# A change to a kernel

A Trainium2 kernel in Tile for eight cores. Each change is traced through the code before it is run; then its result is given, and at the end why.

## The inputs

From the reference program:

~~~python
D_MODEL = 1024
BATCH = 1
SEQ = 512
DEPTH = 1
CHUNK = 64
N_META = 16
LEAD = CHUNK - N_META
Q_BLOCK = 128
FOX_HEADS = 8
FOX_HEAD_DIM = 64
FOX_WIDTH = FOX_HEADS * FOX_HEAD_DIM
GDN_HEADS = 8
GDN_KEY_DIM = 128
GDN_VAL_DIM = 128
GDN_K_WIDTH = GDN_HEADS * GDN_KEY_DIM
GDN_V_WIDTH = GDN_HEADS * GDN_VAL_DIM
GDN_CONV_CH = 2 * GDN_K_WIDTH + GDN_V_WIDTH
CONV_WIDTH = 4
D_FF = ((8 * D_MODEL + 3 * 256 - 1) // (3 * 256)) * 256
IN_SPLIT_SIZES = (FOX_WIDTH, FOX_WIDTH, FOX_WIDTH, FOX_HEADS,
                  GDN_K_WIDTH, GDN_K_WIDTH, GDN_V_WIDTH,
                  GDN_HEADS, GDN_HEADS, GDN_V_WIDTH,
                  D_MODEL, D_MODEL)
IN_WIDTH = sum(IN_SPLIT_SIZES)
ALPHA = (2.0 * DEPTH) ** 0.25
BETA = (8.0 * DEPTH) ** -0.25
LN_EPS = 1e-5
NORM_EPS = 1e-6
kernel_name = 'hybrid_fox_gdn_deepnorm_block'
_drawn_inputs = setup_float32
def setup_float32(seed: int = 0) -> dict:
    key = jax.random.key(0)
    ks = jax.random.split(key, 20)
    def nrm(k, shape, scale):
        return jax.random.normal(k, shape, jnp.float32) * scale
    dt = jnp.exp(jax.random.uniform(ks[8], (DEPTH, GDN_HEADS), jnp.float32,
                                    minval=float(np.log(1e-3)), maxval=float(np.log(1e-1))))
    return {
        'x': nrm(ks[0], (BATCH, SEQ, D_MODEL), 1.0),
        'meta_tokens': nrm(ks[1], (N_META, D_MODEL), 1.0),
        'ln_in_g': 1.0 + nrm(ks[2], (D_MODEL,), 0.02),
        'ln_in_b': nrm(ks[3], (D_MODEL,), 0.02),
        'w_in': nrm(ks[4], (DEPTH, D_MODEL, IN_WIDTH), D_MODEL ** -0.5),
        'b_f': 3.0 + nrm(ks[5], (DEPTH, FOX_HEADS), 0.1),
        'conv_w': nrm(ks[6], (DEPTH, CONV_WIDTH, GDN_CONV_CH), CONV_WIDTH ** -0.5),
        'a_log': jnp.log(jax.random.uniform(ks[7], (DEPTH, GDN_HEADS), jnp.float32, minval=1.0, maxval=16.0)),
        'dt_bias': dt + jnp.log(-jnp.expm1(-dt)),
        'gdn_norm_w': 1.0 + nrm(ks[9], (DEPTH, GDN_VAL_DIM), 0.02),
        'w_out_a': nrm(ks[10], (DEPTH, FOX_WIDTH, D_MODEL), FOX_WIDTH ** -0.5),
        'w_out_b': nrm(ks[11], (DEPTH, GDN_V_WIDTH, D_MODEL), GDN_V_WIDTH ** -0.5),
        'w_o': nrm(ks[12], (DEPTH, D_MODEL, D_MODEL), D_MODEL ** -0.5 * BETA),
        'ln1_g': 1.0 + nrm(ks[13], (DEPTH, D_MODEL), 0.02),
        'ln1_b': nrm(ks[14], (DEPTH, D_MODEL), 0.02),
        'w_gate': nrm(ks[15], (DEPTH, D_MODEL, D_FF), D_MODEL ** -0.5),
        'w_up': nrm(ks[16], (DEPTH, D_MODEL, D_FF), D_MODEL ** -0.5),
        'w_down': nrm(ks[17], (DEPTH, D_FF, D_MODEL), D_FF ** -0.5 * BETA),
        'ln2_g': 1.0 + nrm(ks[18], (DEPTH, D_MODEL), 0.02),
        'ln2_b': nrm(ks[19], (DEPTH, D_MODEL), 0.02),
    }
def setup_float32(seed=0):
    import zlib
    import numpy as np
    out = dict(_drawn_inputs(seed))
    spreads = {}
    factors = {'b_f': 64.0,
     'gdn_norm_w': 24.609,
     'ln1_b': 2.744,
     'ln2_g': 24.606,
     'ln2_b': 24.093,
     'w_out_a': 5.759}
    for name, (base, spread) in spreads.items():
        noise = np.random.default_rng([zlib.crc32(name.encode()), seed]).standard_normal(out[name].shape)
        drawn = base * np.exp(spread * noise) if base else spread * noise
        out[name] = __import__('jax').numpy.asarray(drawn.astype(out[name].dtype))
    for name, factor in factors.items():
        out[name] = (out[name] * factor).astype(out[name].dtype)
    return out
def setup_inputs():
    return {k: jnp.asarray(v).astype(jnp.bfloat16) for k, v in setup_float32(0).items()}
~~~

## The kernel

This version passes the check below. Parts that the changes do not touch are left out, as marked.

~~~python
import numpy as np
import ml_dtypes
import concourse.bass as bass
from concourse import mybir
BF = mybir.dt.bfloat16
F32 = mybir.dt.float32
AF = mybir.ActivationFunctionType
OP = mybir.AluOpType
AX = mybir.AxisListType
ALPHA = 2.0 ** 0.25
LN_EPS = 1e-5
NORM_EPS = 1e-6
D = 1024
DFF = 2816
COL = dict(qa=0, ka=512, va=1024, fa=1536, gb=1544, ab=4616, bb=4624, zb=4632, ga=5656, gbt=6680)
GROUPS = [(0, 3, 112, 384), (3, 5, 384, 640)]
FB = [(0, 128), (128, 128), (256, 96)]
C8 = ("core_a", "core_b", "hbm")
def input_shard_spec():
    return {"w_gate": (None, None, C8), "w_up": (None, None, C8), "w_down": (None, C8, None)}
def _consts():
    p = np.arange(128)
    ident = np.eye(128)
    lstrict = (p[:, None] > p[None, :]).astype(np.float64)
    j = p[:, None]
    i = p[None, :]
    m_d = ((i > j) & (i // 16 == j // 16)).astype(np.float64)
    m_o = ((i > j) & (i // 16 != j // 16)).astype(np.float64)
    neg = np.where(i > j, -1e30, 0.0)
    ones = np.ones((128, 128))
    uext = (p[:, None] <= np.arange(640)[None, :]).astype(np.float64)
    return np.concatenate([ident, lstrict, m_d, m_o, neg, ones, uext], axis=1)
def kernel(tc, ins, outs):
    nc = tc.nc
    out = outs[0]
    G8 = [list(range(8))]
    v, s, pe, gp, sy = nc.vector, nc.scalar, nc.tensor, nc.gpsimd, nc.sync
    w_in = ins["w_in"][0]
    cst_np = _consts()
    cst_d = nc.inline_tensor(cst_np.astype(ml_dtypes.bfloat16), name="cst_d")
    a2 = np.kron(np.ones((2, 2)), np.eye(64)) / 2
    a4 = np.kron(np.ones((4, 4)), np.eye(32)) / 4
    avg_np = np.concatenate([a2, -a2, a4, -a4], axis=1)
    avg_d = nc.inline_tensor(avg_np.astype(np.float32), name="avg_d")
    import contextlib
    es = contextlib.ExitStack()
    with es:
        cp = es.enter_context(tc.tile_pool(name="cp", bufs=1))
        sp = es.enter_context(tc.tile_pool(name="sp", bufs=1))
        pp = es.enter_context(tc.tile_pool(name="pp", bufs=2, space=bass.MemoryType.PSUM))
        pb = es.enter_context(tc.tile_pool(name="pb", bufs=1, space=bass.MemoryType.PSUM))
        def S(name, shape, dt=BF, bufs=None, tag=None):
            return sp.tile(shape, dt, name=name, tag=tag or name, **({} if bufs is None else dict(bufs=bufs)))
        def PS(shape, dt=F32, q="M"):
            return pp.tile(shape, dt, name="ps" + q, tag=q)
        xt = [S(f"x{c}", [128, 1024]) for c in range(5)]
        cst = cp.tile([128, cst_np.shape[1]], BF, name="cst")
        hnT = S("hnT", [128, 8, 640])
        nhalf = cp.tile([128, 8], F32, name="nhalf")
        idpad = cp.tile([128, 512], BF, name="idpad")
        v.memset(idpad[:, 128:512], 0.0)
        v.memset(xt[0][96:112, :], 0.0)
        v.memset(nhalf[:], -0.5)
        v.memset(hnT[:, :, 0:112], 0.0)
        def loadx(eng, c):
            eng.dma_start(out=xt[c][:], in_=ins["x"][0, 128 * (c - 1):128 * c, :])
        s.dma_start(out=xt[0][112:128, :], in_=ins["meta_tokens"][:, :])
        loadx(sy, 1)
        s.dma_start(out=cst[:, 0:128], in_=cst_d[:, 0:128])
        loadx(sy, 2)
        loadx(s, 3)
        loadx(sy, 4)
        dummy = S("dummy", [128, 1], F32)
        s.activation(out=dummy[:], in_=nhalf[:, 0:1], func=AF.Exp)
        rows = cp.tile([28, 128], BF, name="rows")
        for n, nm in enumerate(("ln_in_g", "ln_in_b")):
            gp.dma_start(out=rows[8 * n:8 * n + 8, :], in_=ins[nm][:].rearrange("(k p) -> k p", p=128))
        ident = cst[:, 0:128]
        lstrict = cst[:, 128:256]
        m_d = cst[:, 256:384]
        m_o = cst[:, 384:512]
        negm = cst[:, 512:640]
        ones = cst[:, 640:768]
        uext = cst[:, 768:1408]
        def warm(n, w=384):
            pw = pb.tile([128, 1024], F32, name="pw", tag="big")
            for _ in range(n):
                pe.matmul(pw[:, 0:w], idpad[:, 128:256], idpad[:, 128:128 + w], start=True, stop=True)
        warm(26)
        pid_sy = sy.partition_id()
        for jj in range(3):
            sy.dma_start(out=rows[16 + 4 * jj:20 + 4 * jj, :],
                         in_=ins["conv_w"][0, :, 1024 * jj:1024 * jj + 1024][:, bass.ds(pid_sy * 128, 128)])
        wfab = cp.tile([128, 8, 3], BF, name="wfab")
        par = cp.tile([128, 3], BF, name="par")
        wqkv = cp.tile([128, 8, 384], BF, name="wqkv")
        def wslice(col, width, pid):
            return w_in[:, COL[col]:COL[col] + 8 * width][:, bass.ds(pid * width, width)].rearrange("(k p) c -> p k c", p=128)
        def load_qkv(jj):
            sy.dma_start(out=wqkv[:, :, 128 * jj:128 * jj + 128],
                         in_=w_in[:, 1544 + 1024 * jj:2568 + 1024 * jj][:, bass.ds(pid_sy * 128, 128)].rearrange("(k p) c -> p k c", p=128))
# ... lines 102 to 105 left out
        for n, nm in enumerate(("b_f", "dt_bias", "a_log")):
            sy.dma_start(out=par[:, n:n + 1], in_=ins[nm][:, bass.ds(pid_sy, 1)].partition_broadcast(128).rearrange("p a b -> p (a b)"))
        load_qkv(2)
        load_qkv(0)
        sy.dma_start(out=cst[:, 128:768], in_=cst_d[:, 128:768])
        sy.dma_start(out=cst[:, 768:1408], in_=cst_d[:, 768:1408])
        wvz = cp.tile([128, 8, 192], BF, name="wvz")
        sy.dma_start(out=wvz[:, :, 64:192], in_=wslice("zb", 128, pid_sy))
        sy.dma_start(out=wvz[:, :, 0:64], in_=wslice("va", 64, pid_sy))
        wqk = cp.tile([128, 8, 128], BF, name="wqk")
        sy.dma_start(out=wqk[:, :, 0:64], in_=wslice("qa", 64, pid_sy))
        sy.dma_start(out=wqk[:, :, 64:128], in_=wslice("ka", 64, pid_sy))
        gnw = cp.tile([128, 128], BF, name="gnw")
        sy.dma_start(out=gnw[:], in_=ins["gdn_norm_w"][0:1, :].partition_broadcast(128).rearrange("p a b -> p (a b)"))
        def wchunk(nm, view, shape, tag=None, bufs=1):
            t = cp.tile([128] + list(shape), BF, name="w_" + nm, tag=tag or "w_" + nm, bufs=bufs)
            sy.dma_start(out=t[:], in_=view)
            return t
        def rowsw(ap, r0, n):
            return ap[r0:r0 + n * 128, :].rearrange("(k p) c -> p k c", p=128)
        def gate_chunk(n):
            return wchunk(f"g{n}", w_in[:, COL["ga"] + 512 * n:COL["ga"] + 512 * n + 512].rearrange("(k p) c -> p k c", p=128), (8, 512), tag="wgate", bufs=2)
        wgate = [gate_chunk(0), gate_chunk(1)]
        woa = wchunk("oa", rowsw(ins["w_out_a"][0], 0, 4), (4, 1024))
        wob = cp.tile([128, 8, 1024], BF, name="wob", tag="wob")
        for n in range(2):
            sy.dma_start(out=wob[:, 4 * n:4 * n + 4, :], in_=rowsw(ins["w_out_b"][0], 512 * n, 4))
        wo = [wchunk(f"o{n}", rowsw(ins["w_o"][0], 512 * n, 4), (4, 1024)) for n in range(2)]
        wgu = cp.tile([128, 8, 704], BF, name="wgu")
        sy.dma_start(out=wgu[:, :, 0:352], in_=ins["w_gate"][0].rearrange("(k p) c -> p k c", p=128))
        sy.dma_start(out=wgu[:, :, 352:704], in_=ins["w_up"][0].rearrange("(k p) c -> p k c", p=128))
        wd = cp.tile([128, 3, 1024], BF, name="wd")
        sy.dma_start(out=wd[:, 0:2, :], in_=ins["w_down"][0][0:256, :].rearrange("(k p) c -> p k c", p=128))
        sy.dma_start(out=wd[0:96, 2, :], in_=ins["w_down"][0][256:352, :])
        ln1g = cp.tile([128, 512], BF, name="ln1g")
        for h in range(2):
            sy.dma_start(out=ln1g[64 * h:64 * h + 64, :],
                         in_=ins["ln1_g"][0:1, 512 * h:512 * h + 512].partition_broadcast(64).rearrange("p a b -> p (a b)"))
        b1row = cp.tile([1, 1024], BF, name="b1row")
        sy.dma_start(out=b1row[:], in_=ins["ln1_b"][0:1, :])
        avg = cp.tile([128, 512], F32, name="avg")
        sy.dma_start(out=avg[:], in_=avg_d[:, :])
        ln2g = cp.tile([128, 256], BF, name="ln2g")
        ln2b = cp.tile([128, 256], BF, name="ln2b")
        for t, nm in ((ln2g, "ln2_g"), (ln2b, "ln2_b")):
            for h in range(4):
                sy.dma_start(out=t[32 * h:32 * h + 32, :],
                             in_=ins[nm][0:1, 256 * h:256 * h + 256].partition_broadcast(32).rearrange("p a b -> p (a b)"))
        wgate += [gate_chunk(2), gate_chunk(3)]
        psr = PS([128, 28], BF)
        pe.transpose(psr[:, 0:28], rows[:], ident[0:28, 0:28])
        rc = cp.tile([128, 28], F32, name="rc")
        v.tensor_copy(out=rc[:], in_=psr[:, 0:28])
        mvs = [S(f"mv{c}", [128, 5], F32) for c in range(5)]
        def stats(c):
            r0 = 96 if c == 0 else 0
            m = mvs[c][r0:128, :]
            x = xt[c][r0:128, :]
            if c == 3:
                junk = S("junk", [128, 1024], tag="V3")
                s.activation(out=junk[:], in_=x, func=AF.Copy, scale=-1.0 / 1024.0, accum_out=m[:, 4:5])
                s.activation(out=junk[:], in_=x, func=AF.Square, bias=m[:, 4:5], accum_out=m[:, 1:2])
                return
            st = S(f"st{c}", [128, 2, 6], F32)
            for hh in range(2):
                v.bn_stats(out=st[r0:128, hh, :], in_=x[:, 512 * hh:512 * hh + 512])
            v.bn_aggr(out=m[:, 0:2], in_=st[r0:128].rearrange("p a b -> p (a b)"))
            v.tensor_scalar(out=m[:, 2:3], in0=m[:, 1:2], scalar1=LN_EPS, scalar2=None, op0=OP.add)
            return gp.tensor_tensor(out=m[:, 3:4], in0=m[:, 2:3], in1=nhalf[r0:128, 0:1], op=OP.pow)
        def norm(c):
            r0 = 96 if c == 0 else 0
            m = mvs[c][r0:128, :]
            x = xt[c][r0:128, :]
            if c == 3:
                s.activation(out=x, in_=x, func=AF.Identity, scale=m[:, 3:4], bias=m[:, 1:2])
            else:
                v.tensor_scalar(out=x, in0=x, scalar1=m[:, 0:1], scalar2=m[:, 3:4], op0=OP.subtract, op1=OP.mult)
        def to_feature_major(gi, k):
            t0, t1, c0, c1 = GROUPS[gi]
            pst = PS([128, 384], BF, q="ABM"[k % 3])
            for c in range(t0, t1):
                r0 = 96 if c == 0 else 0
                pe.transpose(pst[:, 128 * (c - t0) + r0:128 * (c - t0) + 128], xt[c][r0:128, 128 * k:128 * k + 128], ident[r0:128, r0:128])
            src = pst[:, c0 - 128 * t0:c1 - 128 * t0]
            if k % 2 == gi:
                s.activation(out=hnT[:, k, c0:c1], in_=src, func=AF.Identity, scale=rc[:, k:k + 1], bias=rc[:, 8 + k:9 + k])
            else:
                v.tensor_scalar(out=hnT[:, k, c0:c1], in0=src, scalar1=rc[:, k:k + 1], scalar2=rc[:, 8 + k:9 + k], op0=OP.mult, op1=OP.add)
        ET = mybir.EngineType
        with tc.manual_schedule(engines={ET.DVE, ET.Activation, ET.Pool}):
            stats(0)
            stats(1)
            stats(2)
            stats(3)
            m = mvs[3]
            norm(0)
            norm(1)
            v.tensor_scalar(out=m[:, 2:3], in0=m[:, 1:2], scalar1=1.0 / 1024.0, scalar2=LN_EPS, op0=OP.mult, op1=OP.add)
            gp.tensor_tensor(out=m[:, 3:4], in0=m[:, 2:3], in1=nhalf[:, 0:1], op=OP.pow)
            norm(2)
            last_pow = stats(4).ins
            v.tensor_tensor(out=m[:, 1:2], in0=m[:, 4:5], in1=m[:, 3:4], op=OP.mult)
            norm(3)
            for k in range(4):
                to_feature_major(0, k)
            norm(4)
            for k in range(4, 8):
                to_feature_major(0, k)
            for k in range(8):
                to_feature_major(1, k)
        diag = [[cp.tile([128, 128], BF, name=f"dg{jj}{i}") for i in range(4)] for jj in range(3)]
        for jj in (1, 2, 0):
            for i in range(4):
                v.tensor_scalar(out=diag[jj][i][:], in0=ident, scalar1=rc[:, 16 + 4 * jj + i:17 + 4 * jj + i], scalar2=None, op0=OP.mult)
        parf = cp.tile([128, 3], F32, name="parf")
        v.tensor_copy(out=parf[:], in_=par[:])
        nea = cp.tile([128, 1], F32, name="nea")
        s.activation(out=nea[:], in_=parf[:, 2:3], func=AF.Exp)
        v.tensor_scalar(out=nea[:], in0=nea[:], scalar1=-1.0, scalar2=None, op0=OP.mult)
        gw = cp.tile([128, 128], F32, name="gw")
        gp.tensor_scalar(out=gw[:], in0=gnw[:], scalar1=0.5, scalar2=None, op0=OP.mult)
        psf = PS([128, 5, 3])
        for c in range(5):
            for k in range(8):
                pe.matmul(psf[:, c, :], hnT[:, k, 128 * c:128 * c + 128], wfab[:, k, :], start=(k == 0), stop=(k == 7))
        sc = S("sc", [128, 2, 5], F32)
        v.tensor_scalar(out=sc[:, 0, :], in0=psf[:, :, 0], scalar1=parf[:, 0:1], scalar2=-1.0, op0=OP.add, op1=OP.mult)
        v.tensor_scalar(out=sc[:, 1, :], in0=psf[:, :, 1], scalar1=parf[:, 1:2], scalar2=None, op0=OP.add)
        sa = S("sa", [128, 2, 5], F32)
        v.tensor_scalar(out=sa[:], in0=sc[:], scalar1=-1.0, scalar2=None, op0=OP.mult)
        v.tensor_tensor(out=sa[:], in0=sa[:], in1=sc[:], op=OP.min)
        s.activation(out=sa[:], in_=sa[:], func=AF.Exp)
        ln_ins = s.activation(out=sa[:], in_=sa[:], func=AF.Ln, bias=1.0).ins
        v.tensor_scalar(out=sc[:], in0=sc[:], scalar1=0.0, scalar2=None, op0=OP.max)
        v.tensor_tensor(out=sc[:], in0=sc[:], in1=sa[:], op=OP.add)
        gcol = S("gcol", [128, 5], F32)
        v.tensor_scalar(out=gcol[:], in0=sc[:, 1, :], scalar1=nea[:], scalar2=None, op0=OP.mult)
        hi = S("hi", [128, 2, 5])
        lo = S("lo", [128, 2, 5], F32)
# ... lines 245 to 252 left out
        bet = S("bet", [128, 5], F32)
        with tc.issue_after(ln_ins):
            s.activation(out=bet[:], in_=psf[:, :, 2], func=AF.Tanh, scale=0.5)
        v.tensor_scalar(out=bet[:], in0=bet[:], scalar1=0.5, scalar2=0.5, op0=OP.mult, op1=OP.add)
        cb = [S(f"cb{jj}", [128, 640], tag=f"x{jj}") for jj in range(3)]
        cv = [S(f"cv{jj}", [128, 640]) for jj in range(3)]
        for jj in range(3):
            with tc.issue_after(last_pow):
                gp.memset(cb[jj][:, 96:112], 0.0)
                gp.memset(cv[jj][:, 0:112], 0.0)
        qT = S("qT", [128, 640])
        kT = S("kT", [128, 640])
        with tc.issue_after(last_pow):
            gp.memset(qT[64:128, :], 0.0)
            gp.memset(qT[64:65, :], 1.0)
            gp.memset(qT[96:97, :], 1.0)
            gp.memset(kT[64:128, :], 0.0)
            gp.tensor_copy(out=idpad[:, 0:128], in_=ident)
        vf = S("vf", [128, 5, 64])
        zw = S("zw", [128, 5, 128])
# ... lines 273 to 277 left out
        bigs = [S(f"big{n}", [128, 4096]) for n in range(4)]
        def part(n, i, w):
            return bigs[n][:, 5 * w * i:5 * w * (i + 1)].rearrange("p (c w) -> p c w", w=w)
        Nd, No, Ld, Lo, X0, N2 = [part(0, i, 128) for i in range(6)]
# ... lines 282 to 286 left out
        MT = S("MT", [128, 5, 128])
# ... lines 288 to 299 left out
        Yb = S("Yb", [128, 4, 128])
        def bc3(m, nt):
            return m.unsqueeze(1).broadcast_to([128, nt, 128])
        flip = [0]
        def evac(o, i, scale=None):
            flip[0] = (flip[0] + 1) % 3
            if flip[0]:
                s.activation(out=o, in_=i, func=AF.Copy, scale=1.0 if scale is None else scale)
            elif scale is None:
                v.tensor_copy(out=o, in_=i)
            else:
                v.tensor_scalar(out=o, in0=i, scalar1=scale, scalar2=None, op0=OP.mult)
        for gi, (t0, t1, c0, c1) in enumerate(GROUPS):
            nt = t1 - t0
            T = range(t0, t1)
# ... lines 315 to 391 left out
            evac(Lo[:, c1st:t1, :], psl[:, c1st - t0:nt, 128:256])
            def mm_add(dst, lt, src):
                ps = PS([128, nt, 128], q=q)
                for c in T:
                    pe.matmul(ps[:, c - t0, :], lt[:, c, :], src[:, c, :], start=True, stop=True)
                v.tensor_tensor(out=dst[:, gl, :], in0=ps[:], in1=src[:, gl, :], op=OP.add)
            def mm_all(dst, terms, tiles=None, scale=None):
                tiles = list(tiles if tiles is not None else T)
                ps = PS([128, len(tiles), 128], q=q)
                for n, c in enumerate(tiles):
                    for a, (l, r) in enumerate(terms):
                        lt = ident if l is None else l[:, c, :]
                        pe.matmul(ps[:, n, :], lt, r[:, c, :], start=(a == 0), stop=(a == len(terms) - 1))
                evac(dst[:, tiles[0]:tiles[-1] + 1, :], ps[:], scale)
            def mm_vec(dst, src, lt, tiles):
                tiles = list(tiles)
                for a in range(0, len(tiles), 2):
# ... lines 409 to 433 left out
            TT = range(c1st, t1)
# ... lines 435 to 467 left out
        sg = [S(f"sg{n}", [128, 8, 64], F32) for n in range(2)]
        def gate(n):
            ps = PS([128, 4, 64])
            for m in range(4):
                for k in range(8):
                    pe.matmul(ps[:, m, :], wgate[n][:, k, 128 * m:128 * m + 128], hoT[:, k, :], start=(k == 0), stop=(k == 7))
            dst = sg[n // 2][:, 4 * (n % 2):4 * (n % 2) + 4, :]
            s.activation(out=dst, in_=ps[:], func=AF.Tanh, scale=0.5)
            gp.tensor_scalar(out=dst, in0=dst, scalar1=1.0, scalar2=0.5 / ALPHA, op0=OP.add, op1=OP.mult)
# ... lines 477 to 512 left out
        psc = pb.tile([1, 1024], F32, name="psc", tag="big")
# ... lines 514 to 524 left out
        for c in range(1, 5):
            ps = pb.tile([128, 1024], F32, name="big", tag="big")
# ... lines 527 to 536 left out
            nmx = S(f"nmx{c}", [128, 1], F32)
            v.reduce_max(out=nmx[:], in_=ps[:, base:base + nkeys], axis=AX.X, negate=True)
            P = S("P", [128, 640], bufs=2)
            with tc.issue_after(last_pow):
                gp.memset(P[:, 0:112], 0.0)
            sm = S(f"sm{c}", [128, 2], F32)
            s.activation(out=P[:, 112:end], in_=ps[:, base:base + nkeys], func=AF.Exp, bias=nmx[:], accum_out=sm[:, 0:1])
            v.reciprocal(out=sm[:, 1:2], in_=sm[:, 0:1])
            pt = PS([128, 5, 128], BF)
            for kc in range(c + 1):
                pe.transpose(pt[:, kc, :], P[:, 128 * kc:128 * kc + 128], ident)
            PT = S("PT", [128, 5, 128], BF, bufs=2)
            evac(PT[:, 0:c + 1, :], pt[:, 0:c + 1, :])
            py = PS([128, 64])
            for kc in range(c + 1):
                pe.matmul(py[:], PT[:, kc, :], vf[:, kc, :], start=(kc == 0), stop=(kc == c))
            v.tensor_scalar(out=Ya[:, c - 1, :], in0=py[:], scalar1=sm[:, 1:2], scalar2=None, op0=OP.mult)
            if c in (2, 4):
                gate(1 + c // 2)
        R1a = S("R1a", [64, 8, 64])
        R1b = S("R1b", [64, 8, 128])
        pat = "R (S p) t f -> S (t p) R f"
        with tc.collective(replica_groups=G8, shared_outs=[R1a[:], R1b[:]], sems=2) as cc:
            ia = cc.remote_dma_broadcast_einops(R1a[:], Ya[:], remote_sem=cc.sems[0], rearrange=pat)
            ib = cc.remote_dma_broadcast_einops(R1b[:], Yb[:], remote_sem=cc.sems[1], rearrange=pat)
            cc.wait_inc(cc.sems[0], ia, acquire=[R1a[:]])
            cc.wait_inc(cc.sems[1], ib, acquire=[R1b[:]])
        yT = S("yT", [128, 12, 64], tag="x2")
        pst = PS([128, 4, 64], BF, q="A")
        for n in range(4):
            pe.transpose(pst[:, n, :], R1a[:, 2 * n:2 * n + 2, :].rearrange("p a b -> p (a b)"), ident[0:64, 0:64])
        v.tensor_copy(out=yT[:, 0:4, :], in_=pst[:])
        pst = PS([128, 8, 64], BF, q="B")
        for n in range(8):
            pe.transpose(pst[:, n, :], R1b[:, n, :], ident[0:64, 0:64])
        s.copy(out=yT[:, 4:8, :], in_=pst[:, 0:4, :])
        v.tensor_copy(out=yT[:, 8:12, :], in_=pst[:, 4:8, :])
        mixT = S("mixT", [128, 8, 64], tag="x1")
        tA = S("tA", [128, 8, 64], F32, tag="x0")
        psA = PS([128, 8, 64], q="A")
# ... lines 577 to 579 left out
        v.tensor_tensor(out=tA[:], in0=sg[0][:], in1=psA[:], op=OP.mult)
        for hh in range(4):
            psB = PS([128, 2, 64], q="BM"[hh % 2])
            for m in range(2):
                for k in range(8):
                    pe.matmul(psB[:, m, :], wob[:, k, 128 * (2 * hh + m):128 * (2 * hh + m) + 128], yT[:, 4 + k, :], start=(k == 0), stop=(k == 7))
            sl = slice(2 * hh, 2 * hh + 2)
            tB = S("tB", [128, 2, 64], F32, bufs=2)
            v.tensor_tensor(out=tB[:], in0=sg[1][:, sl, :], in1=psB[:], op=OP.mult)
            v.tensor_tensor(out=mixT[:, sl, :], in0=tB[:], in1=tA[:, sl, :], op=OP.add)
        def ln_parts(ps, tagn, a, xm, ones_row, mid):
            st = S("lst" + tagn, [128, 8], F32)
            v.bn_stats(out=st[:, 0:6], in_=ps[:])
            v.bn_aggr(out=st[:, 6:8], in_=st[:, 0:6])
            v.scalar_tensor_tensor(out=st[:, 7:8], in0=st[:, 6:7], scalar=st[:, 6:7], in1=st[:, 7:8], op0=OP.mult, op1=OP.add)
            pq = PS([128, 3])
            pe.matmul(pq[:], ones_row[:], epsr[:], start=True, stop=False, skip_group_check=True)
            pe.matmul(pq[:, 1:3], avg[:, a:a + 128], st[:, 6:8], start=False, stop=False, skip_group_check=True)
            pe.matmul(pq[:, 0:1], avg[:, a + 128:a + 256], st[:, 6:7], start=False, stop=True, skip_group_check=True)
            mm = S("lmm" + tagn, [128, 5], F32)
            v.tensor_copy(out=mm[:, 0:3], in_=pq[:])
            v.scalar_tensor_tensor(out=mm[:, 3:4], in0=mm[:, 0:1], scalar=mm[:, 1:2], in1=mm[:, 2:3], op0=OP.mult, op1=OP.add)
            gp.tensor_tensor(out=mm[:, 4:5], in0=mm[:, 3:4], in1=nhalf[:, 0:1], op=OP.pow)
            mid(xm, mm[:, 0:1])
            return mm[:, 4:5]
        onesr = cp.tile([1, 128], F32, name="onesr")
        v.memset(onesr[:], 1.0)
        epsr = cp.tile([1, 3], F32, name="epsr")
        v.memset(epsr[:, 0:2], 0.0)
        v.memset(epsr[:, 2:3], LN_EPS / ALPHA ** 2)
        psz = PS([128, 512], q="A")
        for jj in range(4):
            for hh in range(2):
                o = psz[64 * hh:64 * hh + 64, 0:512] if jj == 0 else psz[64 * hh:64 * hh + 64, 128 * jj:128 * jj + 128]
                pe.matmul(o, hoT[:, 4 * hh + jj, :], idpad[:] if jj == 0 else ident, start=(jj == 0), stop=False,
                          tile_position=(0, 64 * hh), skip_group_check=True)
        for k in range(8):
            for hh in range(2):
                pe.matmul(psz[64 * hh:64 * hh + 64, :], mixT[:, k, :], wo[k // 4][:, k % 4, 512 * hh:512 * hh + 512], start=False, stop=(k == 7),
                          tile_position=(0, 64 * hh), skip_group_check=True)
        xn = S("xn", [128, 512], tag="x3")
        xm = S("xm", [128, 512], tag="x4")
        hP = [S(f"hP{n}", [128, 4, 64]) for n in range(2)]
        pT = [PS([128, 256], q="BM"[n]) for n in range(2)]
        for n in range(2):
            pe.matmul(pT[n][:], idpad[0:1, 128:256], idpad[0:1, 128:384], start=True, stop=False, skip_group_check=True)
            for jj in range(4):
                k = 4 * n + jj
                pe.matmul(pT[n][:, 64 * jj:64 * jj + 64], b1row[0:1, 128 * k:128 * k + 128], ones[0:1, 0:64], start=False, stop=False, skip_group_check=True)
        warm(4)
        def centre(o, nm):
            v.scalar_tensor_tensor(out=o[:], in0=psz[:], scalar=nm, in1=ln1g[:], op0=OP.add, op1=OP.mult)
        rstd = ln_parts(psz, "1", 0, xm, onesr, centre)
        warm(5)
        v.tensor_scalar(out=xn[:], in0=xm[:], scalar1=rstd, scalar2=None, op0=OP.mult)
        for n in range(2):
            for jj in range(4):
                pe.matmul(pT[n][:, 64 * jj:64 * jj + 64], xn[64 * n:64 * n + 64, 128 * jj:128 * jj + 128], ident[64 * n:64 * n + 64, 64 * n:64 * n + 64],
                          start=False, stop=(jj == 3), skip_group_check=True)
        v.tensor_copy(out=hP[0][:].rearrange("p k t -> p (k t)"), in_=pT[0][:])
        s.copy(out=hP[1][:].rearrange("p k t -> p (k t)"), in_=pT[1][:])
        warm(14)
        def h1blk(k):
            return hP[k // 4][:, k % 4, :]
        hall = S("hall", [128, 2, 8, 256], tag="big0")
        part_ = S("partial", [128, 4, 1024], tag="big1")
        R2 = S("R2", [128, 2, 8, 256], tag="big2")
        ev = cp.tile([128, 8, 1024], BF, name="ev", tag="wob")
        actT = S("actT", [128, 3, 2, 256], tag="hnT")
        with tc.collective(replica_groups=G8, shared_outs=[hall[:], R2[:], ev[:]], sems=6) as cc:
            for n in range(2):
                inc = cc.remote_dma_broadcast_einops(hall[:, n], hP[n][:].rearrange("p k t -> p (k t)"), remote_sem=cc.sems[n], repeat="R p f -> S p R f")
                cc.wait_inc(cc.sems[n], inc, acquire=[hall[:, n]])
            for hf in range(2):
                psu = [[PS([128, 256], q="ABM"[m]) for g in range(2)] for m in range(3)]
                for n in range(2):
                    for m, (o, w) in enumerate(FB):
                        for g in range(2):
                            for kk, k in enumerate(range(4 * n, 4 * n + 4)):
                                mv_ = hall[:, n].rearrange("p r (k t i) -> p t r k i", k=4, t=4)[:, 2 * hf:2 * hf + 2, :, kk, :]
                                pe.matmul(psu[m][g][0:w, :], wgu[:, k, 352 * g + o:352 * g + o + w], mv_, start=(n == 0 and kk == 0), stop=(n == 1 and kk == 3))
                for m, (o, w) in enumerate(FB):
                    tf = S("tf", [128, 256], F32, bufs=2)
                    s.activation(out=tf[0:w, :], in_=psu[m][0][0:w, :], func=AF.Tanh, scale=0.5)
                    sf = S("sf", [128, 256], F32, bufs=2)
                    v.scalar_tensor_tensor(out=sf[0:w, :], in0=tf[0:w, :], scalar=1.0, in1=psu[m][0][0:w, :], op0=OP.add, op1=OP.mult)
                    v.scalar_tensor_tensor(out=actT[0:w, m, hf, :], in0=sf[0:w, :], scalar=0.5 / ALPHA, in1=psu[m][1][0:w, :], op0=OP.mult, op1=OP.mult)
            def down(hf, nh):
                for t2 in range(2):
                    psd = PS([128, 512], q="AB"[t2])
                    for m, (o, w) in enumerate(FB):
                        pe.matmul(psd[:], actT[0:w, m, hf, 128 * t2:128 * t2 + 128], wd[0:w, m, 512 * nh:512 * nh + 512], start=(m == 0), stop=(m == 2))
                    o_ = part_[:, 2 * hf + t2, 512 * nh:512 * nh + 512]
                    if t2 == 0:
                        s.copy(out=o_, in_=psd[:])
                    else:
                        v.tensor_copy(out=o_, in_=psd[:])
                return sum(cc.remote_dma_broadcast_einops(
                    R2[32 * fq:32 * fq + 32, hf], part_[:, 2 * hf:2 * hf + 2, 256 * fq:256 * fq + 256],
                    remote_sem=cc.sems[2 + hf], rearrange="R (S p) t f -> S (t p) R f") for fq in (2 * nh, 2 * nh + 1))
            def finish(hf):
                psy = PS([128, 256], q="AB"[hf])
                for j in range(2):
                    for fq in range(4):
                        o_ = psy[32 * fq:32 * fq + 32, 128 * j:256] if j == 0 else psy[32 * fq:32 * fq + 32, 128:256]
                        pe.matmul(o_, h1blk(2 * fq + j)[:, 32 * hf:32 * hf + 32], idpad[:, 0:256] if j == 0 else ident, start=(j == 0), stop=False,
                                  tile_position=(0, 32 * fq), skip_group_check=True)
                for r in range(8):
                    pe.matmul(psy[:], ident, R2[:, hf, r, :], start=False, stop=(r == 7), skip_group_check=True)
                xf = S(f"xf{hf}", [128, 256], F32, tag=f"sg{hf}")
                def centre_g(o, nm, psy=psy):
                    v.scalar_tensor_tensor(out=o[:], in0=psy[:], scalar=nm, in1=ln2g[:], op0=OP.add, op1=OP.mult)
                rstd = ln_parts(psy, f"2{hf}", 256, xf, onesr, centre_g)
                fin = S(f"fin{hf}", [128, 256])
                v.scalar_tensor_tensor(out=fin[:], in0=xf[:], scalar=rstd, in1=ln2b[:], op0=OP.mult, op1=OP.add)
                return fin
            def gather(hf, fin):
                tot = sum(cc.remote_dma_broadcast_einops(
                    ev[32 * hf:32 * hf + 32, :, 256 * fq:256 * fq + 256], fin[32 * fq:32 * fq + 32, :],
                    remote_sem=cc.sems[4 + hf], repeat="R p f -> S p R f") for fq in range(4))
                cc.wait_inc(cc.sems[4 + hf], tot, acquire=[ev[32 * hf:32 * hf + 32]])
                for t2 in range(2):
                    eng = (sy, s)[t2]
                    q0 = 32 * hf + 16 * t2
                    r0 = 256 * hf + 128 * t2
                    eng.dma_start(out=out[0, r0:r0 + 128, :].rearrange("(r i) f -> i r f", r=8), in_=ev[q0:q0 + 16, :, :])
            tot = down(0, 0) + down(0, 1)
            cc.wait_inc(cc.sems[2], tot, acquire=[R2[:, 0]])
            tot = down(1, 0)
            fin0 = finish(0)
            tot += down(1, 1)
            cc.wait_inc(cc.sems[3], tot, acquire=[R2[:, 1]])
            gather(0, fin0)
            gather(1, finish(1))
~~~

## The check

Each version is built for the chip and then run in the instruction-level simulator with its race detector on. The run must end, and the outputs must be finite and agree with the reference within bounds. A version can fail by a data race, a semaphore race, a deadlock, NaN or inf, wrong values, a read of memory that it has not written, or a refusal by the build. The simulator fills memory that was never written with NaN and refuses most reads of bytes that still belong to an earlier tile. Tile gives a tile its slot at its first write; tiles of one tag take their slots in the order in which the code first writes them, while other ready work may be reordered; a deadlock over slots is found when the kernel is built.

## Change 1, to the kernel above

~~~diff
--- before.py
+++ after.py
@@ -40,7 +40,7 @@
     cst_d = nc.inline_tensor(cst_np.astype(ml_dtypes.bfloat16), name="cst_d")
     a2 = np.kron(np.ones((2, 2)), np.eye(64)) / 2
     a4 = np.kron(np.ones((4, 4)), np.eye(32)) / 4
-    avg_np = np.concatenate([a2, -a2, a4, -a4], axis=1)
+    avg_np = np.concatenate([a2, a4], axis=1)
     avg_d = nc.inline_tensor(avg_np.astype(np.float32), name="avg_d")
     import contextlib
     es = contextlib.ExitStack()
@@ -82,11 +82,12 @@
         negm = cst[:, 512:640]
         ones = cst[:, 640:768]
         uext = cst[:, 768:1408]
-        def warm(n, w=384):
+        def warm(n, after=None, w=384):
             pw = pb.tile([128, 1024], F32, name="pw", tag="big")
-            for _ in range(n):
-                pe.matmul(pw[:, 0:w], idpad[:, 128:256], idpad[:, 128:128 + w], start=True, stop=True)
-        warm(26)
+            with tc.issue_after(after) if after is not None else contextlib.nullcontext():
+                for _ in range(n):
+                    r = pe.matmul(pw[:, 0:w], idpad[:, 128:256], idpad[:, 128:128 + w], start=True, stop=True)
+            return r.ins
         pid_sy = sy.partition_id()
         for jj in range(3):
             sy.dma_start(out=rows[16 + 4 * jj:20 + 4 * jj, :],
@@ -143,7 +144,7 @@
                          in_=ins["ln1_g"][0:1, 512 * h:512 * h + 512].partition_broadcast(64).rearrange("p a b -> p (a b)"))
         b1row = cp.tile([1, 1024], BF, name="b1row")
         sy.dma_start(out=b1row[:], in_=ins["ln1_b"][0:1, :])
-        avg = cp.tile([128, 512], F32, name="avg")
+        avg = cp.tile([128, 256], F32, name="avg")
         sy.dma_start(out=avg[:], in_=avg_d[:, :])
         ln2g = cp.tile([128, 256], BF, name="ln2g")
         ln2b = cp.tile([128, 256], BF, name="ln2b")
@@ -152,31 +153,26 @@
                 sy.dma_start(out=t[32 * h:32 * h + 32, :],
                              in_=ins[nm][0:1, 256 * h:256 * h + 256].partition_broadcast(32).rearrange("p a b -> p (a b)"))
         wgate += [gate_chunk(2), gate_chunk(3)]
-        psr = PS([128, 28], BF)
-        pe.transpose(psr[:, 0:28], rows[:], ident[0:28, 0:28])
-        rc = cp.tile([128, 28], F32, name="rc")
-        v.tensor_copy(out=rc[:], in_=psr[:, 0:28])
         mvs = [S(f"mv{c}", [128, 5], F32) for c in range(5)]
         def stats(c):
             r0 = 96 if c == 0 else 0
             m = mvs[c][r0:128, :]
             x = xt[c][r0:128, :]
-            if c == 3:
+            if c == 0:
                 junk = S("junk", [128, 1024], tag="V3")
-                s.activation(out=junk[:], in_=x, func=AF.Copy, scale=-1.0 / 1024.0, accum_out=m[:, 4:5])
-                s.activation(out=junk[:], in_=x, func=AF.Square, bias=m[:, 4:5], accum_out=m[:, 1:2])
+                s.activation(out=junk[r0:128, :], in_=x, func=AF.Copy, scale=-1.0 / 1024.0, accum_out=m[:, 4:5])
+                s.activation(out=junk[r0:128, :], in_=x, func=AF.Square, bias=m[:, 4:5], accum_out=m[:, 1:2])
                 return
             st = S(f"st{c}", [128, 2, 6], F32)
             for hh in range(2):
                 v.bn_stats(out=st[r0:128, hh, :], in_=x[:, 512 * hh:512 * hh + 512])
             v.bn_aggr(out=m[:, 0:2], in_=st[r0:128].rearrange("p a b -> p (a b)"))
-            v.tensor_scalar(out=m[:, 2:3], in0=m[:, 1:2], scalar1=LN_EPS, scalar2=None, op0=OP.add)
-            return gp.tensor_tensor(out=m[:, 3:4], in0=m[:, 2:3], in1=nhalf[r0:128, 0:1], op=OP.pow)
+            return gp.tensor_scalar(out=m[:, 3:4], in0=m[:, 1:2], scalar1=LN_EPS, scalar2=-0.5, op0=OP.add, op1=OP.pow)
         def norm(c):
             r0 = 96 if c == 0 else 0
             m = mvs[c][r0:128, :]
             x = xt[c][r0:128, :]
-            if c == 3:
+            if c == 0:
                 s.activation(out=x, in_=x, func=AF.Identity, scale=m[:, 3:4], bias=m[:, 1:2])
             else:
                 v.tensor_scalar(out=x, in0=x, scalar1=m[:, 0:1], scalar2=m[:, 3:4], op0=OP.subtract, op1=OP.mult)
@@ -192,31 +188,40 @@
             else:
                 v.tensor_scalar(out=hnT[:, k, c0:c1], in0=src, scalar1=rc[:, k:k + 1], scalar2=rc[:, 8 + k:9 + k], op0=OP.mult, op1=OP.add)
         ET = mybir.EngineType
-        with tc.manual_schedule(engines={ET.DVE, ET.Activation, ET.Pool}):
+        rc = cp.tile([128, 28], F32, name="rc")
+        with tc.manual_schedule(engines={ET.DVE, ET.Activation, ET.Pool, ET.PE}):
+            warm(20)
+            psr = PS([128, 28], BF)
+            pe.transpose(psr[:, 0:28], rows[:], ident[0:28, 0:28])
+            warm(5)
             stats(0)
             stats(1)
             stats(2)
+            m = mvs[0][96:128, :]
+            v.tensor_scalar(out=m[:, 2:3], in0=m[:, 1:2], scalar1=1.0 / 1024.0, scalar2=None, op0=OP.mult)
+            gp.tensor_scalar(out=m[:, 3:4], in0=m[:, 2:3], scalar1=LN_EPS, scalar2=-0.5, op0=OP.add, op1=OP.pow)
+            v.tensor_tensor(out=m[:, 1:2], in0=m[:, 4:5], in1=m[:, 3:4], op=OP.mult)
+            norm(1)
+            norm(0)
+            norm(2)
             stats(3)
-            m = mvs[3]
-            norm(0)
-            norm(1)
-            v.tensor_scalar(out=m[:, 2:3], in0=m[:, 1:2], scalar1=1.0 / 1024.0, scalar2=LN_EPS, op0=OP.mult, op1=OP.add)
-            gp.tensor_tensor(out=m[:, 3:4], in0=m[:, 2:3], in1=nhalf[:, 0:1], op=OP.pow)
-            norm(2)
+            v.tensor_copy(out=rc[:], in_=psr[:, 0:28])
             last_pow = stats(4).ins
-            v.tensor_tensor(out=m[:, 1:2], in0=m[:, 4:5], in1=m[:, 3:4], op=OP.mult)
+            for k in range(3):
+                to_feature_major(0, k)
             norm(3)
-            for k in range(4):
+            for k in range(3, 6):
                 to_feature_major(0, k)
             norm(4)
-            for k in range(4, 8):
+            for k in range(6, 8):
                 to_feature_major(0, k)
             for k in range(8):
                 to_feature_major(1, k)
         diag = [[cp.tile([128, 128], BF, name=f"dg{jj}{i}") for i in range(4)] for jj in range(3)]
-        for jj in (1, 2, 0):
-            for i in range(4):
-                v.tensor_scalar(out=diag[jj][i][:], in0=ident, scalar1=rc[:, 16 + 4 * jj + i:17 + 4 * jj + i], scalar2=None, op0=OP.mult)
+        with tc.issue_after(last_pow):
+            for jj in (1, 2, 0):
+                for i in range(4):
+                    gp.tensor_scalar(out=diag[jj][i][:], in0=ident, scalar1=rc[:, 16 + 4 * jj + i:17 + 4 * jj + i], scalar2=None, op0=OP.mult)
         parf = cp.tile([128, 3], F32, name="parf")
         v.tensor_copy(out=parf[:], in_=par[:])
         nea = cp.tile([128, 1], F32, name="nea")
@@ -587,26 +592,20 @@
             tB = S("tB", [128, 2, 64], F32, bufs=2)
             v.tensor_tensor(out=tB[:], in0=sg[1][:, sl, :], in1=psB[:], op=OP.mult)
             v.tensor_tensor(out=mixT[:, sl, :], in0=tB[:], in1=tA[:, sl, :], op=OP.add)
-        def ln_parts(ps, tagn, a, xm, ones_row, mid):
-            st = S("lst" + tagn, [128, 8], F32)
+        def ln_parts(ps, tagn, a, xm, mid):
+            st = S("lst" + tagn, [128, 9], F32)
             v.bn_stats(out=st[:, 0:6], in_=ps[:])
             v.bn_aggr(out=st[:, 6:8], in_=st[:, 0:6])
             v.scalar_tensor_tensor(out=st[:, 7:8], in0=st[:, 6:7], scalar=st[:, 6:7], in1=st[:, 7:8], op0=OP.mult, op1=OP.add)
+            v.tensor_scalar(out=st[:, 8:9], in0=st[:, 6:7], scalar1=-1.0, scalar2=None, op0=OP.mult)
             pq = PS([128, 3])
-            pe.matmul(pq[:], ones_row[:], epsr[:], start=True, stop=False, skip_group_check=True)
-            pe.matmul(pq[:, 1:3], avg[:, a:a + 128], st[:, 6:8], start=False, stop=False, skip_group_check=True)
-            pe.matmul(pq[:, 0:1], avg[:, a + 128:a + 256], st[:, 6:7], start=False, stop=True, skip_group_check=True)
+            pair = pe.matmul(pq[:], avg[:, a:a + 128], st[:, 6:9], start=True, stop=True).ins
             mm = S("lmm" + tagn, [128, 5], F32)
             v.tensor_copy(out=mm[:, 0:3], in_=pq[:])
-            v.scalar_tensor_tensor(out=mm[:, 3:4], in0=mm[:, 0:1], scalar=mm[:, 1:2], in1=mm[:, 2:3], op0=OP.mult, op1=OP.add)
-            gp.tensor_tensor(out=mm[:, 4:5], in0=mm[:, 3:4], in1=nhalf[:, 0:1], op=OP.pow)
-            mid(xm, mm[:, 0:1])
-            return mm[:, 4:5]
-        onesr = cp.tile([1, 128], F32, name="onesr")
-        v.memset(onesr[:], 1.0)
-        epsr = cp.tile([1, 3], F32, name="epsr")
-        v.memset(epsr[:, 0:2], 0.0)
-        v.memset(epsr[:, 2:3], LN_EPS / ALPHA ** 2)
+            v.scalar_tensor_tensor(out=mm[:, 3:4], in0=mm[:, 0:1], scalar=mm[:, 2:3], in1=mm[:, 1:2], op0=OP.mult, op1=OP.add)
+            gp.tensor_scalar(out=mm[:, 4:5], in0=mm[:, 3:4], scalar1=LN_EPS / ALPHA ** 2, scalar2=-0.5, op0=OP.add, op1=OP.pow)
+            mid(xm, mm[:, 2:3])
+            return mm[:, 4:5], pair
         psz = PS([128, 512], q="A")
         for jj in range(4):
             for hh in range(2):
@@ -615,7 +614,7 @@
                           tile_position=(0, 64 * hh), skip_group_check=True)
         for k in range(8):
             for hh in range(2):
-                pe.matmul(psz[64 * hh:64 * hh + 64, :], mixT[:, k, :], wo[k // 4][:, k % 4, 512 * hh:512 * hh + 512], start=False, stop=(k == 7),
+                last_o = pe.matmul(psz[64 * hh:64 * hh + 64, :], mixT[:, k, :], wo[k // 4][:, k % 4, 512 * hh:512 * hh + 512], start=False, stop=(k == 7),
                           tile_position=(0, 64 * hh), skip_group_check=True)
         xn = S("xn", [128, 512], tag="x3")
         xm = S("xm", [128, 512], tag="x4")
@@ -626,19 +625,19 @@
             for jj in range(4):
                 k = 4 * n + jj
                 pe.matmul(pT[n][:, 64 * jj:64 * jj + 64], b1row[0:1, 128 * k:128 * k + 128], ones[0:1, 0:64], start=False, stop=False, skip_group_check=True)
-        warm(4)
+        warm(4, last_o.ins)
         def centre(o, nm):
             v.scalar_tensor_tensor(out=o[:], in0=psz[:], scalar=nm, in1=ln1g[:], op0=OP.add, op1=OP.mult)
-        rstd = ln_parts(psz, "1", 0, xm, onesr, centre)
-        warm(5)
+        rstd, pair = ln_parts(psz, "1", 0, xm, centre)
+        warm(7, pair)
         v.tensor_scalar(out=xn[:], in0=xm[:], scalar1=rstd, scalar2=None, op0=OP.mult)
         for n in range(2):
             for jj in range(4):
-                pe.matmul(pT[n][:, 64 * jj:64 * jj + 64], xn[64 * n:64 * n + 64, 128 * jj:128 * jj + 128], ident[64 * n:64 * n + 64, 64 * n:64 * n + 64],
+                last_t = pe.matmul(pT[n][:, 64 * jj:64 * jj + 64], xn[64 * n:64 * n + 64, 128 * jj:128 * jj + 128], ident[64 * n:64 * n + 64, 64 * n:64 * n + 64],
                           start=False, stop=(jj == 3), skip_group_check=True)
         v.tensor_copy(out=hP[0][:].rearrange("p k t -> p (k t)"), in_=pT[0][:])
         s.copy(out=hP[1][:].rearrange("p k t -> p (k t)"), in_=pT[1][:])
-        warm(14)
+        warm(12, last_t.ins)
         def h1blk(k):
             return hP[k // 4][:, k % 4, :]
         hall = S("hall", [128, 2, 8, 256], tag="big0")
@@ -689,7 +688,7 @@
                 xf = S(f"xf{hf}", [128, 256], F32, tag=f"sg{hf}")
                 def centre_g(o, nm, psy=psy):
                     v.scalar_tensor_tensor(out=o[:], in0=psy[:], scalar=nm, in1=ln2g[:], op0=OP.add, op1=OP.mult)
-                rstd = ln_parts(psy, f"2{hf}", 256, xf, onesr, centre_g)
+                rstd, _ = ln_parts(psy, f"2{hf}", 128, xf, centre_g)
                 fin = S(f"fin{hf}", [128, 256])
                 v.scalar_tensor_tensor(out=fin[:], in0=xf[:], scalar=rstd, in1=ln2b[:], op0=OP.mult, op1=OP.add)
                 return fin
@@ -705,9 +704,9 @@
                     eng.dma_start(out=out[0, r0:r0 + 128, :].rearrange("(r i) f -> i r f", r=8), in_=ev[q0:q0 + 16, :, :])
             tot = down(0, 0) + down(0, 1)
             cc.wait_inc(cc.sems[2], tot, acquire=[R2[:, 0]])
-            tot = down(1, 0)
+            tot = down(1, 0) + down(1, 1)
+            cc.wait_inc(cc.sems[3], tot, acquire=[R2[:, 1]])
             fin0 = finish(0)
-            tot += down(1, 1)
-            cc.wait_inc(cc.sems[3], tot, acquire=[R2[:, 1]])
+            fin1 = finish(1)
             gather(0, fin0)
-            gather(1, finish(1))
+            gather(1, fin1)
~~~

### Trace

1. The hunks, in order.
 - `avg_np` goes from four blocks (512 columns) to two, `[a2, a4]` (256 columns).
 - `warm` gains `after`, wraps its matmuls in `issue_after` or a null context, and returns `r.ins`; the early `warm(26)` goes.
 - Tile `avg` shrinks to `[128, 256]` F32.
 - The `psr` transpose and the `rc` copy move down. `stats` and `norm` take the ScalarE path for tile 0 instead of tile 3; pow becomes `gp.tensor_scalar(... add, pow)`.
 - `manual_schedule` takes in PE, with `warm(20)`, the `psr` transpose, `warm(5)` and a new order of stats and norms.
 - `diag` moves from VectorE to GpSimd behind `last_pow`.
 - `ln_parts`: `st` has 9 columns, there is one matmul into `pq`, new column roles, and no `onesr`/`epsr`.
 - Three `warm` calls get an anchor and other counts; `last_o`, `last_t` and `pair` are kept.
 - `finish` passes `a=128`; the order of `down`, the wait on `cc.sems[3]`, `finish` and `gather` changes.

2. `avg`. `a2` and `a4` are each 128x128, so the array is 128x256 and the DMA `avg[:] <- avg_d[:, :]` matches the tile. The reads are `avg[:, a:a + 128]` with `a=0` (columns 0:128, `a2`) and `a=128` (columns 128:256, `a4`). Does a printed read still go to 256 or beyond? The old call with 256 is replaced, and the `a + 128:a + 256` read is removed. In bounds.

3. `warm`. `contextlib` is imported above the definition. The new parameter sits in second place, where `w` was; no printed call ever passed `w` by position. `r` is set because each `n` is at least 4. `pw` is `[128,1024]` F32 on tag `big`, one slot; the matmul writes columns 0:384 (1536 bytes, within one bank). It reads `idpad[:, 128:512]`, written by `v.memset(idpad[:, 128:512], 0.0)` earlier in the code. `warm(20)` and `warm(5)` make two successive tiles of one slot, and the second waits only on PE's own earlier matmuls. No other engine holds that slot then.

4. Can the PE order inside `manual_schedule` close a cycle? PE runs 20 warm matmuls, the `psr` transpose, 5 warm matmuls, then the transposes of `to_feature_major`. `psr` needs `rows` (two GpSimd-issued DMAs and three on `sy`) and `ident` (a DMA on `s`). All are issued in code before the block, and none waits for PE. GpSimd's DMAs stand ahead of its pows. No edge leads back.

5. The other three queues by hand.
 - ScalarE: Copy and Square of tile 0, `norm(0)`, then evacuations.
 - VectorE: bn_stats of tiles 1 and 2, `m[:, 2:3]` of tile 0 (waits for Square), the product `m[:, 1:2]` (waits for pow 0), `norm(1)`, `norm(2)`, stats 3, the `rc` copy, stats 4, evacuations with `norm(3)` and `norm(4)` between.
 - GpSimd: pow 1, 2, 0, 3, 4.
 Pow 0 waits for VectorE's `m[:, 2:3]`, which precedes the product that waits for pow 0. `norm(0)` follows Square on ScalarE and waits for the product. Each wait points to an entry reached earlier. No cycle.

6. Does tile 0's arithmetic hold? Copy with scale -1/1024 accumulates -mean in column 4; Square with bias -mean accumulates the sum of squared deviations in column 1. Column 2 is that over 1024, column 3 is (col2 + LN_EPS)^-0.5, and column 1 is overwritten with -mean*rstd after column 2 has read it. Identity gives rstd*x - mean*rstd. Rows 96:112 of `xt[0]` are zeros from the memset, so variance 0 gives 1e-5^-0.5, about 316, and output 0: finite. Tile 3 now has mean in column 0 and rstd in column 3, which the VectorE branch reads. `junk[r0:128, :]` is written on 32 partitions only and nothing reads it.

7. `psr` and `rc`. The first M tile is now `psr`; `to_feature_major(0, 2)` takes the second M slot, and k=5 needs the first back. Does its release come in time? `v.tensor_copy(out=rc[:], in_=psr[:, 0:28])` is on VectorE before every evacuation, so yes. For k=6, tag A needs k=0 evacuated, which is ScalarE's first evacuation. Last trip, group 1 k=7: tag B, evacuated on ScalarE since 7 % 2 = 1. Its inputs are tiles 3 and 4, normalised by `norm(3)` and `norm(4)`, both earlier on VectorE. `rc` is written in full (28 columns) before its first read.

8. Operands of the new GpSimd work. Pow instructions use SBUF fp32 columns and immediates; no PSUM operand, which the Trainium skill's PSUM page forbids for GpSimd. The pow op itself already ran there as `tensor_tensor`; whether the two-op `tensor_scalar` form with pow is accepted the Trainium skill does not say, but a two-op GpSimd `tensor_scalar` stands in `gate`. `diag` reads `ident` and `rc`, both SBUF, with an fp32 `[128,1]` scalar and bf16 output. `last_pow` is a GpSimd instruction, so `issue_after` adds an edge on that same engine, forward only. Its predecessor needs nothing from `diag`.

9. `ln_parts`. `bn_aggr` gives mean and variance in columns 6 and 7; column 7 becomes mean² + var; column 8 is -mean, written before the matmul reads `st[:, 6:9]`. The result `pq[:]` is 128x3, K = 128, one group with `start=True, stop=True`, so no older bits matter. By symmetry of `a2`/`a4`, `pq` = mean, E[x²], -mean. Column 3 = mean*(-mean) + E[x²] = variance. The epsilon LN_EPS/ALPHA², formerly in `epsr` column 2, is now added in the pow. `mid(xm, mm[:, 2:3])` passes -mean, as the `add` in `centre` requires. The sign and the column agree.

10. Anchors. `last_o` is the final psz matmul, `last_t` the final `pT` matmul, `pair` the averaging matmul; all PE. `warm(7, pair)` waits for `pair`, which waits on statistics of `psz`; none of these waits for a warm matmul other than in PE order. Does `big` block? The last attention `ps` on it is read by reduce_max and Exp, neither behind a warm. M holds `pT[1]` and `pq`: two slots, two tiles. `onesr` and `epsr` have no printed reader left.

11. The tail. `tot` for half 1 is now `down(1, 0) + down(1, 1)`, the same sum of four broadcasts, waited once on `cc.sems[3]`. Could a core wait there while a peer's sends sit behind something this core owes? Each peer's half-1 sends need only `actT` and `part_`; they precede `finish` and `gather` in code. `R2[:, 0]` is acquired before `finish(0)`, `R2[:, 1]` before `finish(1)`. `finish(0)` takes `psy` from A, `finish(1)` from B; the `down` tiles there are freed by their copies into `part_`. `xf0`/`xf1` use tags `sg0`/`sg1`, and `lst20`/`lst21`, `lmm20`/`lmm21`, `fin0`/`fin1` are distinct, so computing `fin1` before `gather(0)` overwrites nothing. `gather` keeps semaphores 4 and 5.

12. The left-out lines (conv, the GDN solve, part of `mm_vec`) consume `diag` and `hnT`, whose contents are unchanged in meaning. The riskiest new access is the read of `rc` after its copy moved into the block; it is closed by that copy's place ahead of all evacuations. A small residue is the GpSimd `tensor_scalar` with pow. No fault is met, so the forecast is that the version passes.

Verdict before the run: it passes the check (chance of passing: 87 in 100).

### Result

The version was refused by the build.

~~~text
AssertionError: tensor_scalar on nc.gpsimd: op0=add and op1=pow must each be one of bypass, add, subtract, mult, max, min, is_equal, is_gt, is_ge, is_le, is_lt, the Pool engine's TENSOR_SCALAR op set (neuron-cc: NCC_IXCG966 "Instruction engine check failed (Pool)"; a bit-vector op pair is a Vector-engine-only form there, NCC_IBIR766). not_equal and the bit-vector ops run on nc.vector.tensor_scalar; divide, pow, mod and abs_max on neither engine's tensor_scalar
~~~

## Trying a fix

The message refuses a `tensor_scalar` on `nc.gpsimd` with op0=add and op1=pow: add is in the Pool set and pow is not, and pow runs on neither engine's `tensor_scalar`. The change wrote that pair three times: in the return of `stats`, for tile 0 in the scheduled block, and in `ln_parts`. `stats(0)` returns early, so `stats(1)` meets it first; the other two would be refused next. The old code had pow only as `gp.tensor_tensor` with `nhalf`. A repair can supply each epsilon add apart and keep that pow form. Column 2 can hold variance plus `LN_EPS` in `stats`; tile 0's `mult` has a free second op. In `ln_parts`, where the `epsr` matmul is gone, column 3 takes the add in place on VectorE, which keeps the single averaging matmul.

~~~diff
--- before.py
+++ after.py
@@ -168,5 +168,6 @@
                 v.bn_stats(out=st[r0:128, hh, :], in_=x[:, 512 * hh:512 * hh + 512])
             v.bn_aggr(out=m[:, 0:2], in_=st[r0:128].rearrange("p a b -> p (a b)"))
-            return gp.tensor_scalar(out=m[:, 3:4], in0=m[:, 1:2], scalar1=LN_EPS, scalar2=-0.5, op0=OP.add, op1=OP.pow)
+            v.tensor_scalar(out=m[:, 2:3], in0=m[:, 1:2], scalar1=LN_EPS, scalar2=None, op0=OP.add)
+            return gp.tensor_tensor(out=m[:, 3:4], in0=m[:, 2:3], in1=nhalf[r0:128, 0:1], op=OP.pow)
         def norm(c):
             r0 = 96 if c == 0 else 0
@@ -199,6 +200,6 @@
             stats(2)
             m = mvs[0][96:128, :]
-            v.tensor_scalar(out=m[:, 2:3], in0=m[:, 1:2], scalar1=1.0 / 1024.0, scalar2=None, op0=OP.mult)
-            gp.tensor_scalar(out=m[:, 3:4], in0=m[:, 2:3], scalar1=LN_EPS, scalar2=-0.5, op0=OP.add, op1=OP.pow)
+            v.tensor_scalar(out=m[:, 2:3], in0=m[:, 1:2], scalar1=1.0 / 1024.0, scalar2=LN_EPS, op0=OP.mult, op1=OP.add)
+            gp.tensor_tensor(out=m[:, 3:4], in0=m[:, 2:3], in1=nhalf[96:128, 0:1], op=OP.pow)
             v.tensor_tensor(out=m[:, 1:2], in0=m[:, 4:5], in1=m[:, 3:4], op=OP.mult)
             norm(1)
@@ -604,5 +605,6 @@
             v.tensor_copy(out=mm[:, 0:3], in_=pq[:])
             v.scalar_tensor_tensor(out=mm[:, 3:4], in0=mm[:, 0:1], scalar=mm[:, 2:3], in1=mm[:, 1:2], op0=OP.mult, op1=OP.add)
-            gp.tensor_scalar(out=mm[:, 4:5], in0=mm[:, 3:4], scalar1=LN_EPS / ALPHA ** 2, scalar2=-0.5, op0=OP.add, op1=OP.pow)
+            v.tensor_scalar(out=mm[:, 3:4], in0=mm[:, 3:4], scalar1=LN_EPS / ALPHA ** 2, scalar2=None, op0=OP.add)
+            gp.tensor_tensor(out=mm[:, 4:5], in0=mm[:, 3:4], in1=nhalf[:, 0:1], op=OP.pow)
             mid(xm, mm[:, 2:3])
             return mm[:, 4:5], pair
~~~

All three pows return to the form that the earlier version built, and each epsilon is added once. Every new VectorE add stands before its pow and waits for nothing that follows it, so no cycle arises. No tile grows, and both inputs of each pow start on the same partition. The refusal came before the later lines were built, so `diag` on GpSimd, the anchored `warm` calls or the PE schedule may still hide a fault; this is the main remaining risk. Chance of passing: 84 in 100.

The patched version passed the check.

The run confirms that the refused pair stood at these three sites only and that nothing it hid fails the check; `diag` on GpSimd, the anchored `warm` calls and the scheduled PE order went through. The patch cures the fault for the check, though the version was not run on a chip. It gives up the fused add and pow, with one VectorE add more in `stats` and in `ln_parts`. No hunk was tested alone.

## Why change 1 failed

The deciding rule is in the message alone: each engine's `tensor_scalar` has its own op set, and pow is in neither engine's. Before the change the power was always a `gp.tensor_tensor`, a different instruction, reading its exponent from `nhalf`, with epsilon added earlier by VectorE or by the `epsr` matmul. That form protected these lines.

On a chip. The build refuses this version, so no program exists and nothing reaches a chip.

The trace in hindsight. Step 8 went wrong. It came to the right instruction and raised the right doubt, then leaned on "a two-op GpSimd `tensor_scalar` stands in `gate`". That one uses `op0=OP.add, op1=OP.mult`, so it shows that two ops are allowed, not that pow is. The pow known to work was a `tensor_tensor`, and op sets do not carry over between instructions. Step 12 called the doubt "a small residue".

The printed code gave a warning, not the proof: at every pow it read -0.5 from the tile `nhalf`, with epsilon added in an earlier instruction, though a `tensor_scalar` with immediates would have been shorter.

Step 5's queue orders match the code. Step 1 has a small slip: all three later `warm` calls get an anchor, but only two get another count, since `warm(4)` stays at 4. Step 11 speaks of a core waiting at `cc.wait_inc`; by default that call only declares the coming count and holds no engine, and later accesses to the acquired part of `R2` wait. Neither slip bears on the refusal. Step 9's algebra holds: the patched version keeps the roles of the three columns and still adds epsilon after the variance is formed, only on VectorE and ahead of the pow.

To carry over. When a change moves an ALU op from one instruction form to another on the same engine, as pow from GpSimd `tensor_tensor` to `tensor_scalar`, check that op in the new form's own op set; another op pair in that form is no evidence.
